# A change to a kernel

A Trainium2 kernel in raw Bass. Each change is traced through the code before it is run; then its result is given, and at the end why.

## The inputs

From the reference program:

~~~python
D_MODEL = 1024
BATCH = 1
SEQ = 256
DEPTH = 2
GRID_W = 64
CTX_LEN = 256
ATT_HEADS = 8
ATT_KV_HEADS = 2
ATT_HEAD_DIM = 64
ATT_GROUP = ATT_HEADS // ATT_KV_HEADS
WINDOW = 128
ATT_BLOCK = 128
ATT_SPAN = ATT_BLOCK + 2 * WINDOW
ROPE_THETA = 10000.0
ML_HEADS = 4
ML_QK_DIM = 64
ML_V_DIM = 128
ML_CHUNK = 64
ML_CONV = 5
GATE_CAP = 15.0
ATT_WIDTH = ATT_HEADS * ATT_HEAD_DIM
ATT_KV_WIDTH = ATT_KV_HEADS * ATT_HEAD_DIM
ML_QK_WIDTH = ML_HEADS * ML_QK_DIM
ML_WIDTH = ML_HEADS * ML_V_DIM
ML_GATES = 4 * ML_HEADS
MIX_WIDTH = ATT_WIDTH + ML_WIDTH
SPLIT_SIZES = (ATT_WIDTH, ATT_KV_WIDTH, ATT_KV_WIDTH, ML_QK_WIDTH, ML_QK_WIDTH, ML_WIDTH, ML_WIDTH, ML_GATES)
IN_WIDTH = ATT_WIDTH + 2 * ATT_KV_WIDTH + 2 * ML_QK_WIDTH + 2 * ML_WIDTH + ML_GATES
FFN_DIM = 2816
N_EXPERTS = 8
TOP_K = 2
EPS = 1e-6
HEAD_DIM = 64
N_MIX_HEADS = D_MODEL // HEAD_DIM
CONV_WIDTH = D_MODEL // 4
CONV_GROUPS = CONV_WIDTH // HEAD_DIM
RET_HEADS = (N_MIX_HEADS - CONV_GROUPS) // 2
def setup_inputs(seed=0):
    out = dict(first_inputs(seed))
    for name, value in second_inputs(seed + 1).items():
        if name != "x":
            out[name + "_2"] = value
    return out
def setup_inputs(seed=0):
    import zlib
    import numpy as np
    out = dict(_drawn_inputs(seed))
    spreads = {}
    factors = {'norm1_g': 3.488,
     'norm2_g': 3.143,
     'conv_b': 7.092,
     'attn_sink': 8.0,
     'g_att': 5.706,
     'g_ml': 7.583,
     'b_router': 8.0,
     'rel_bias_2': 5.198}
    for name, (base, spread) in spreads.items():
        noise = np.random.default_rng([zlib.crc32(name.encode()), seed]).standard_normal(out[name].shape)
        drawn = base * np.exp(spread * noise) if base else spread * noise
        out[name] = jnp.asarray(drawn.astype(out[name].dtype))
    for name, factor in factors.items():
        out[name] = (out[name] * factor).astype(out[name].dtype)
    return out
~~~

## The kernel

This version passes the check below. Parts that the changes do not touch are left out, as marked.

~~~python
import math
import numpy as np
import concourse.bass as bass
from concourse import mybir
from contextlib import ExitStack
F32 = mybir.dt.float32
BF16 = mybir.dt.bfloat16
ALU = mybir.AluOpType
ACT = mybir.ActivationFunctionType
AX = mybir.AxisListType
RING = 7
SLOT = 2048
FF = 2816
NF = FF // 128
NEG = -1.0e30
EPS = 1e-6
LN_EPS = 1e-5
ALPHA = (2.0 * 2) ** 0.25
def param_layout():
    names = []
    for l in range(2):
        names += [(f"n1g{l}", 8), (f"n2g{l}", 8), (f"bmod{l}", 48), (f"cw{l}", 20), (f"cb{l}", 4),
                  (f"bg{l}", 1), (f"sink{l}", 8), (f"gatt{l}", 4), (f"gml{l}", 4)]
        names += [(f"cw2{l}", 6), (f"l1g{l}", 8), (f"l1b{l}", 8), (f"l2g{l}", 8), (f"l2b{l}", 8),
                  (f"fcw{l}", NF * 3)]
    names += [("cond", 16), ("br", 8), ("fg", 8), ("rel", 6), ("wr", 64)]
    at, out = 0, {}
    for n, w in names:
        out[n] = (at, w)
        at += w
    return out, at
def const_layout():
    names = [("I", 128), ("M1024", 128), ("M512", 128), ("M128", 128), ("M64", 128), ("R1", 128),
             ("SW", 128), ("R2", 128), ("cos1", 256), ("sin1", 256), ("cos2", 256), ("sin2", 256),
             ("sel", 16), ("eh", 512), ("den", 16), ("mf", 128), ("mb", 128), ("dec", 1536),
             ("oh", 384), ("cm", 256), ("pref", 8), ("e8", 1024)]
    at, out = 0, {}
    for n, w in names:
        out[n] = (at, w)
        at += w
    return out, at
def constants():
    lay, n = const_layout()
    C = np.zeros((128, n), np.float32)
    def put(name, a):
        o, w = lay[name]
        C[:a.shape[0], o:o + w] = a.reshape(a.shape[0], w)
    p = np.arange(128)
    put("I", np.eye(128, dtype=np.float32))
    put("M1024", np.full((128, 128), 1 / 1024))
    put("M512", np.full((128, 128), 1 / 512))
    put("M128", np.full((128, 128), 1 / 128))
    put("M64", np.where(p[:, None] // 64 == p[None] // 64, 1 / 64, 0))
    def rot(half):
        R = np.zeros((128, 128))
        for m in range(128):
            if m % (2 * half) < half:
                R[m + half, m] = -1
            else:
                R[m - half, m] = 1
        return R
    put("R1", rot(16))
    put("R2", rot(32))
    put("SW", np.eye(128)[(p + 64) % 128])
    t = np.arange(256)
    inv1 = np.float32(10000.0) ** (-np.arange(16, dtype=np.float32) / np.float32(16))
    row = (t // 64).astype(np.float32)
    col = (t % 64).astype(np.float32)
    inv2 = np.float32(10000.0) ** (-np.arange(0, 64, 2, dtype=np.float32) / np.float32(64))
    a1 = np.zeros((128, 256), np.float32)
    a2 = np.zeros((128, 256), np.float32)
    for q in range(128):
        d = q % 64
# ... lines 74 to 78 left out
    put("sin2", np.sin(a2))
    sel = np.zeros((16, 4, 4))
    for g in range(4):
        for h in range(4):
            sel[4 * g + h, g, h] = 15.0
    put("sel", sel)
    eh = np.zeros((4, 4, 128))
    den = np.zeros((128, 4, 4))
    for h in range(4):
        eh[h, h] = 1
        den[:, h, h] = 1
    put("eh", eh)
    put("den", den)
    put("mf", np.where(p[:, None] > p[None], NEG, 0))
    put("mb", np.where(p[:, None] < p[None], NEG, 0))
    dec = np.zeros((128, 6, 256))
    diff = t[None] - p[:, None]
    for h in range(6):
        g = np.log(np.float32(1.0 - 2.0 ** (-5.0 - h)))
        dec[:, h] = np.where(diff >= 0, np.exp(np.maximum(diff, 0) * g), 0)
    put("dec", dec)
    oh = np.zeros((32, 384))
    for j in range(384):
        n = 255 - j
        if n < 0:
            continue
        if n < 16:
            b = n
        else:
            b = min(16 + int(np.float32(np.log(np.float32(n / 16))) / np.float32(math.log(8.0)) * 16), 31)
        oh[b, j] = 1
    put("oh", oh)
    k = np.arange(256)
    put("cm", np.where(k[None] - 128 > p[:, None], NEG, 0))
    put("pref", np.broadcast_to(8.0 - np.arange(8), (128, 8)))
    e8 = np.zeros((8, 8, 128))
    for e in range(8):
        e8[e, e] = 1
    put("e8", e8)
    B = np.zeros((128, 384), np.float32)
    B[:, :128] = np.eye(128)
    B[:, 128:256] = np.where(p[None] > p[:, None], NEG, 0)
    B[:, 256:384] = np.where(p[None] < p[:, None], NEG, 0)
    return C, B
class Op:
    def __init__(self, fn, after, sem=None, val=0):
        self.fn, self.sem, self.val = fn, sem, val
        self.after = []
        self.marked = False
        self.dma = sem is not None
        self.wait(*after)
    def wait(self, *after):
        for a in after:
            if isinstance(a, (list, tuple)):
                self.wait(*a)
            elif a is not None:
                a.marked = True
                self.after.append(a)
class Queue:
    def __init__(self, sem):
        self.sem, self.ops, self.pending = sem, [], []
    def do(self, fn, *after):
        op = Op(fn, after)
        op.wait(*self.pending)
        self.pending = []
        self.ops.append(op)
        return op
    def dma(self, fn, sem, val, *after):
        op = Op(fn, after, sem, val)
        op.wait(*self.pending)
        self.pending = []
        self.ops.append(op)
        return op
    def number(self):
        n = 0
        for op in self.ops:
            if op.marked and not op.dma:
                n += 1
                op.sem, op.val = self.sem, n
    def emit(self, e):
        seen = {}
        for op in self.ops:
            need = {}
            for a in op.after:
                k = id(a.sem)
                if a.val > need.get(k, (None, 0))[1]:
                    need[k] = (a.sem, a.val)
            for k, (s, v) in need.items():
                if seen.get(k, 0) < v:
                    seen[k] = v
                    e.wait_ge(s, v)
            ins = op.fn(e)
            if op.dma:
                ins.then_inc(op.sem, 16)
            elif op.marked:
                ins.then_inc(op.sem, 1)
class Slot:
    def __init__(self, n):
        self.n, self.used, self.load, self.last = n, 0, None, None
class Seg:
    def __init__(self, slot, off, w):
        self.slot, self.off, self.w = slot, off, w
class Program:
    pass
def record():
    return []
def build(nc, np_cols, nc_cols, finish_plan):
# ... lines 186 to 188 left out
    with ctx:
        def sb(name, cols, dt=F32):
            return ctx.enter_context(nc.sbuf_tensor(name, [128, cols], dt))
        def sem(name):
            return ctx.enter_context(nc.semaphore(name))
        PE, DV, AC, GP, SP = (Queue(sem(f"s_{x}")) for x in ("pe", "dve", "act", "pool", "sp"))
        s_ring = [sem(f"s_ring{i}") for i in range(RING)]
        s_par, s_out = sem("s_par"), sem("s_out")
        x_in = nc.dram_tensor("in_x", [128, 8 * 512], F32, kind="ExternalInput").ap()
        p_in = nc.dram_tensor("in_p", [128, np_cols], F32, kind="ExternalInput").ap()
        c_in = nc.dram_tensor("in_c", [128, nc_cols], F32, kind="ExternalInput").ap()
        b_in = nc.dram_tensor("in_b", [128, 384], F32, kind="ExternalInput").ap()
        out_d = nc.dram_tensor("out_y", [128, 8 * 256], F32, kind="ExternalOutput").ap()
        scratch = nc.dram_tensor("bias_scratch", [6, 128, 384], F32, kind="Internal").ap()
        ring = sb("ring", RING * SLOT)
        PR = sb("params", np_cols)
        CS = sb("consts", nc_cols)
        CB = sb("constb", 384, BF16)
        XT = sb("XT", 8 * 512)
        HT = sb("HT", 8 * 512)
        BIAS = sb("BIAS", 6 * 256)
        MOD = sb("MOD", 96)
        MS = sb("MS", 32)
        small = sb("small", 256)
        arena = sb("arena", 18800)
        banks = [ctx.enter_context(nc.psum_tensor(f"bank{i}", [128, 512], F32)) for i in range(8)]
        players, _ = param_layout()
        clay, _ = const_layout()
        def par(name, i=0, w=1, rows=128):
            o = players[name][0] + i
            return PR[0:rows, o:o + w]
        def con(name, i=0, w=None, rows=128):
            o, full = clay[name]
            w = full if w is None else w
            return CS[0:rows, o + i:o + i + w]
        def view(t, off, *dims):
            n = 1
            for d in dims:
                n *= d
            a = t[:, off:off + n]
            if len(dims) == 1:
                return a
            names = "abcd"[:len(dims)]
            return a.rearrange(f"p ({' '.join(names)}) -> p {' '.join(names)}",
                               **{names[i]: dims[i] for i in range(len(dims))})
        X = view(XT, 0, 8, 512)
        H = view(HT, 0, 8, 512)
        def seg(key, idx, r0, c0, w):
            if not stream or stream[-1].used + w > SLOT:
                s = Slot(len(stream))
                n = s.n
                dst = ring[:, (n % RING) * SLOT:(n % RING + 1) * SLOT]
                s.load = Op(lambda e, n=n, dst=dst: e.dma_start(dst, W["w"][n]), (),
                            s_ring[n % RING], 16 * (n // RING + 1))
                stream.append(s)
            s = stream[-1]
            g = Seg(s, s.used, w)
            plan.append((key, idx, r0, c0, w, s.n, s.used))
            s.used += w
            return g
        def wap(g, c=0, w=None):
            w = g.w if w is None else w
            o = (g.slot.n % RING) * SLOT + g.off + c
            return ring[:, o:o + w]
        W = {}
        free = [(b, []) for b in range(8)]
        def take():
            b, toks = free.pop(0)
            PE.pending += toks
            return b
        def give(b, *toks):
            free.append((b, list(toks)))
        def mm(out, lhsT, rhs, start, stop, *after, segs=()):
            op = PE.do(lambda e: e.matmul(out, lhsT, rhs, start=start, stop=stop,
                                          skip_group_check=True), *after)
            for g in segs:
                op.wait(g.slot.load)
                g.slot.last = op
            return op
        def tr(out, in_, *after):
            return PE.do(lambda e: e.transpose(out, in_, con("I")), *after)
        def act(out, in_, func, *after, bias=0.0, scale=1.0, accum=None):
            if accum is None:
                return AC.do(lambda e: e.activation(out, in_, func, bias=bias, scale=scale), *after)
            return AC.do(lambda e: e.activation(out, in_, func, bias=bias, scale=scale, accum_out=accum),
                         *after)
        def copy(q, out, in_, *after):
            if q is AC:
                return AC.do(lambda e: e.copy(out, in_), *after)
            return q.do(lambda e: e.tensor_copy(out, in_), *after)
        def tt(out, a, b, op, *after, q=None):
            return (q or DV).do(lambda e: e.tensor_tensor(out, a, b, op), *after)
        def ts(out, a, s1, s2, op0, op1, *after, q=None):
            if s2 is None:
                return (q or DV).do(lambda e: e.tensor_scalar(out, a, s1, None, op0), *after)
            return (q or DV).do(lambda e: e.tensor_scalar(out, a, s1, s2, op0, op1), *after)
        def stt(out, a, s, b, op0, op1, *after):
            return DV.do(lambda e: e.scalar_tensor_tensor(out=out, in0=a, scalar=s, in1=b, op0=op0,
                                                          op1=op1), *after)
        def recip(out, a, *after):
            return DV.do(lambda e: e.reciprocal(out, a), *after)
        def barrier():
            last = [q.ops[-1] for q in (PE, DV, AC, GP) if q.ops]
            for q in (PE, DV, AC, GP):
                q.pending += last
        par_n = [0]
        def load(dst, src, q=None):
            par_n[0] += 16
            return (q or AC).dma(lambda e: e.dma_start(dst, src), s_par, par_n[0])
        loads = [load(PR[:, :], p_in), load(XT[:, :], x_in), load(CS[:, :], c_in)]
        bstage = view(arena, 0, 384)
        loads.append(load(bstage, b_in))
        for q in (PE, DV, AC, GP):
            q.pending += loads
# ... lines 303 to 306 left out
        BI = view(BIAS, 0, 6, 256)
        oh = con("oh", rows=32)
# ... lines 309 to 320 left out
        cm = con("cm")
# ... lines 322 to 340 left out
        def mod_gain(l, name, chunk, *after):
            md = view(MOD, 0, 48, 2)
            ms = view(MS, 0 if name == "n1g" else 16, 8, 2)
            g = par(f"{name}{l}", 0, 8)
            return stt(ms, md[:, 8 * chunk:8 * chunk + 8, :], 1.0,
                       g.unsqueeze(2).to_broadcast([128, 8, 2]), ALU.add, ALU.mult, *after)
        SQ = view(arena, 17264, 2, 512)
        RS = view(arena, 18288, 512)
        sq_free = [None, None]
        def stats(src, nblk, n, mat, eps, *after):
            b = take()
            for k in range(nblk):
                s = act(SQ[:, k % 2, 0:n], src(k), ACT.Square, sq_free[k % 2], *after)
                m = mm(banks[b][:, 0:n], mat, SQ[:, k % 2, 0:n], k == 0, k == nblk - 1, s)
                sq_free[k % 2] = m
            r = RS[:, 0:n]
            o = ts(r, banks[b][:, 0:n], eps, None, ALU.add, None, m)
            give(b, o)
            o = recip(r, r, o)
            return act(r, r, ACT.Sqrt, o)
        def adaln(name, shift, t0, *after):
# ... lines 362 to 375 left out
            return out
        def gemm(key, idx, c0, rhs, n, nk=8, M=128, after=None):
            b = take()
            for k in range(nk):
                g = seg(key, idx, 128 * k, c0, M)
                op = mm(banks[b][0:M, 0:n], wap(g), rhs(k), k == 0, k == nk - 1,
                        after[k] if after else None, segs=[g])
            return b, op
        def gemm_tok(key, idx, c0, w, lhs, toks, after=None):
            gs = [seg(key, idx, 128 * k, c0, w) for k in range(8)]
            for tb in toks:
                b = take()
                for k in range(8):
                    op = mm(banks[b][:, 0:w], lhs(k, tb), wap(gs[k]), k == 0, k == 7,
                            after[k] if after else None, segs=[gs[k]])
                yield tb, b, op
# ... lines 392 to 412 left out
        for l in range(2):
# ... lines 414 to 420 left out
            Q = view(arena, 0, 4, 512)
            KZ = view(arena, 2048, 4, 512)
            V_A = view(arena, 4096, 4, 128)
            OM = view(arena, 4608, 4, 512)
            QM = view(arena, 6656, 2, 512)
            KMZ = view(arena, 7680, 4, 512)
            V_M = view(arena, 9728, 4, 512)
            CP = view(arena, 11776, 4, 520)
            GR = view(arena, 13856, 512)
            TMP = view(arena, 14368, 2, 512)
# ... lines 431 to 434 left out
            tmp_free = [None, None]
            def rope(dst, src_ready, q_ap, i, R, cos, sin, w=256):
                b = take()
                m = mm(banks[b][:, 0:w], con(R), q_ap, True, True, src_ready)
                a = tt(TMP[:, i % 2, 0:w], banks[b][:, 0:w], con(sin), ALU.mult, m, tmp_free[i % 2])
                give(b, a)
                c = tt(dst, q_ap, con(cos), ALU.mult, a)
                d = tt(dst, dst, TMP[:, i % 2, 0:w], ALU.add, c)
                tmp_free[i % 2] = d
                return d
# ... lines 445 to 451 left out
            KA = TMP
            b, op = gemm("w_in", (l,), 512, lambda k: H[:, k, :], 512, after=ht)
            KF = view(arena, 15392, 512)
            KSW = view(arena, 15904, 512)
# ... lines 456 to 533 left out
            AT = H
            PB = view(arena, 11776, 2, 512)
            PT = view(arena, 14368, 2, 4, 256)
# ... lines 537 to 541 left out
            def scores(i):
                h, c, qb = tiles[i]
                nk = 512 if c else 256
                b = take()
                q0 = 256 * c + 128 * qb
                j = 2 * (h // 4) + h % 2
                op = mm(banks[b][:, 0:nk], Q[:, h // 2, q0:q0 + 128], KZ[:, j, 0:nk], True, not c)
                if c:
                    lo = 384 if qb == 0 else 256
                    op = mm(banks[b][:, lo:lo + 128], IB, WM0 if qb == 0 else WM1, False, True)
                score_of[i] = (b, op)
            obank = {}
            scores(0)
            for i, (h, c, qb) in enumerate(tiles):
# ... lines 556 to 559 left out
                P = PB[:, i % 2, 0:128 * nkb]
# ... lines 561 to 585 left out
            ROW = view(arena, 0, 2, 512)
            LF = view(arena, 1024, 2, 512)
            BC = view(arena, 2048, 2, 512)
            MX = view(arena, 3072, 2, 512)
            MLN = view(arena, 11776, 2, 4, 512)[:, :, :, :]
            WD = view(arena, 15872, 2, 512)
            SWD = [view(arena, 0, 2048)]
# ... lines 593 to 607 left out
            def scan(out, a, c, init, o0, o1, *after):
                return DV.do(lambda e: e.tensor_tensor_scan(out, a, c, init, o0, o1), *after)
# ... lines 610 to 629 left out
            UC = small[:, 128:160]
            uc = copy(DV, UC, banks[b][:, 0:32], m)
            give(b, uc)
            MR = view(arena, 4096, 2, 512)
# ... lines 634 to 650 left out
            NUM = MLN
            NB = [view(arena, 4096, 512), view(arena, 5120 - 512 + 0, 512)]
            WT = view(arena, 15872, 2, 512)
            ST = view(arena, 4608 - 4608, 1)
            SWT = view(arena, 5120 - 5120, 1)
            wt_free = [None, None]
            SWR = view(HT, 2048, 4, 512)
# ... lines 658 to 746 left out
            def residual(b, op, m, chunk, lo):
                toks = []
                for c, (u_, v_) in ((0, (256, 512)), (1, (0, 256))):
                    if u_ < lo:
                        continue
                    toks.append(stt(X[:, m, u_:v_], banks[b][:, u_ - lo:v_ - lo],
                                    md[:, 8 * chunk + m, c:c + 1], X[:, m, u_:v_], ALU.mult, ALU.add, op))
                give(b, toks)
                return toks
# ... lines 756 to 759 left out
            barrier()
            ht = adaln("n2g", 3, t0)
            if l == 0:
                G = view(arena, 0, NF, 512)
                AS = view(arena, 11264, 2, 512)
                as_free = [None, None]
                gt = []
                for m in range(NF):
                    ba, oa = gemm("ffn_w1", (0,), 128 * m, lambda k: H[:, k, :], 512, after=ht)
                    bb, ob_ = gemm("ffn_w3", (0,), 128 * m, lambda k: H[:, k, :], 512)
                    s = act(AS[:, m % 2, :], banks[ba][:, :], ACT.Silu, oa, as_free[m % 2])
                    give(ba, s)
                    o = tt(G[:, m, :], AS[:, m % 2, :], banks[bb][:, :], ALU.mult, s, ob_)
                    give(bb, o)
                    as_free[m % 2] = o
                    gt.append(o)
                for m in range(8):
                    b, op = gemm("ffn_w2", (0,), 128 * m, lambda k: G[:, k, :], 512, nk=NF, after=gt)
                    residual(b, op, m, 5, 0)
            else:
                LG = view(small, 0, 2, 8)
                b = take()
                wr = view(PR, players["wr"][0], 8, 8)
                for tb in range(2):
                    for k in range(8):
                        m = mm(banks[b][:, 8 * tb:8 * tb + 8], H[:, k, 256 + 128 * tb:384 + 128 * tb],
                               wr[:, k, :], k == 0, k == 7, ht[k])
                bro = par("br", 0, 8).unsqueeze(1).to_broadcast([128, 2, 8])
                o = tt(LG, banks[b][:, 0:16].rearrange("p (t e) -> p t e", e=8), bro, ALU.add, m)
                give(b, o)
                rt = view(small, 16, 13, 2, 8)
                pref = con("pref").unsqueeze(1).to_broadcast([128, 2, 8])
                def top(src, oneh, val, tmp, *after):
                    o = DV.do(lambda e: e.tensor_reduce(val[:, :, 0:1], src, AX.X, ALU.max), *after)
                    o = tt(tmp, src, val[:, :, 0:1].to_broadcast([128, 2, 8]), ALU.is_equal, o)
                    o = tt(tmp, tmp, pref, ALU.mult, o)
                    o2 = DV.do(lambda e: e.tensor_reduce(val[:, :, 1:2], tmp, AX.X, ALU.max), o)
                    return tt(oneh, tmp, val[:, :, 1:2].to_broadcast([128, 2, 8]), ALU.is_equal, o2)
                oh1, oh2, v1, v2, tm, l2 = (rt[:, i] for i in range(6))
                o1 = top(LG, oh1, v1, tm, o)
                o = stt(l2, oh1, -3.0e38, LG, ALU.mult, ALU.add, o1)
                o2 = top(l2, oh2, v2, tm, o)
                wv = rt[:, 6]
                o = tt(wv[:, :, 0:1], v2[:, :, 0:1], v1[:, :, 0:1], ALU.subtract, o2)
                o = act(wv[:, :, 1:2], wv[:, :, 0:1], ACT.Exp, o)
                o = ts(wv[:, :, 2:3], wv[:, :, 1:2], 1.0, None, ALU.add, None, o)
                o = recip(wv[:, :, 3:4], wv[:, :, 2:3], o)
                o = tt(wv[:, :, 4:5], wv[:, :, 1:2], wv[:, :, 3:4], ALU.mult, o)
                o = tt(oh1, oh1, wv[:, :, 3:4].to_broadcast([128, 2, 8]), ALU.mult, o)
                o = tt(oh2, oh2, wv[:, :, 4:5].to_broadcast([128, 2, 8]), ALU.mult, o)
                cw = rt[:, 7]
                o = tt(cw, oh1, oh2, ALU.add, o)
                CR = view(arena, 13000, 256)
                CE = view(arena, 13312, 8, 256)
                zr = GP.do(lambda e: e.memset(CR, 0.0))
                b = take()
                for tb in range(2):
                    m = mm(banks[b][0:8, 128 * tb:128 * tb + 128], cw[:, tb, :], con("I"), True, True, o)
                cr = copy(DV, CR[0:8, :], banks[b][0:8, 0:256], m, zr)
                give(b, cr)
                for e_ in range(8):
                    b = take()
                    m = mm(banks[b][:, 0:256], con("e8", 128 * e_, 128), CR, True, True, cr)
                    ce = copy(AC, CE[:, e_, :], banks[b][:, 0:256], m)
                    give(b, ce)
                G = view(arena, 0, 2, NF, 256)
                AS = view(arena, 11264, 2, 512)
                as_free = [None, None]
                g_free = [None, None]
                yb = [take() for _ in range(4)]
                n = 0
                for e_ in range(8):
                    gt = []
                    for m in range(NF):
                        ba = take()
                        for key, c0 in (("exp_w1", 0), ("exp_w3", 256)):
                            for k in range(8):
                                g = seg(key, (0, e_), 128 * k, 128 * m, 128)
                                op = mm(banks[ba][:, c0:c0 + 256], wap(g), H[:, k, 256:512],
                                        k == 0, k == 7, ht[k], segs=[g])
                        a_ = AS[:, n % 2, 0:256]
                        s = act(a_, banks[ba][:, 0:256], ACT.Silu, op, as_free[n % 2])
                        t_ = AS[:, n % 2, 256:512]
                        o = tt(t_, a_, banks[ba][:, 256:512], ALU.mult, s)
                        give(ba, o)
                        gg = G[:, e_ % 2, m, :]
                        o = tt(gg, t_, CE[:, e_, :], ALU.mult, o, ce, g_free[e_ % 2])
                        as_free[n % 2] = o
                        gt.append(o)
                        n += 1
                    for m in range(8):
                        dst = banks[yb[m // 2]][:, 256 * (m % 2):256 * (m % 2) + 256]
                        for k in range(NF):
                            g = seg("exp_w2", (0, e_), 128 * k, 128 * m, 128)
                            op = mm(dst, wap(g), G[:, e_ % 2, k, :],
                                    e_ == 0 and k == 0 and m % 2 == 0, e_ == 7 and k == NF - 1,
                                    gt[k], segs=[g])
                    g_free[e_ % 2] = op
                for m in range(8):
                    o = stt(X[:, m, xs], banks[yb[m // 2]][:, 256 * (m % 2):256 * (m % 2) + 256],
                            md[:, 40 + m, 0:1], X[:, m, xs], ALU.mult, ALU.add, op)
                    if m % 2:
                        give(yb[m // 2], o)
            barrier()
        xs = slice(256, 512)
        r = stats(lambda k: X[:, k, xs], 8, 256, con("M1024"), EPS)
        for k in range(8):
            stt(X[:, k, xs], X[:, k, xs], par("fg", k), RS[:, 0:256], ALU.mult, ALU.mult, r)
        barrier()
        def layer_norm(gname, bname):
            b = take()
            for k in range(8):
                m = mm(banks[b][:, 0:256], con("M1024"), X[:, k, xs], k == 0, k == 7)
            mu = SQ[:, 1, 256:512]
            c = copy(DV, mu, banks[b][:, 0:256], m)
            give(b, c)
            sub = [tt(X[:, k, xs], X[:, k, xs], mu, ALU.subtract, c) for k in range(8)]
            b = take()
            for k in range(8):
                s = act(H[:, k, 0:256], X[:, k, xs], ACT.Square, sub[k])
                m = mm(banks[b][:, 0:256], con("M1024"), H[:, k, 0:256], k == 0, k == 7, s)
            r = RS[:, 0:256]
            o = ts(r, banks[b][:, 0:256], LN_EPS, None, ALU.add, None, m)
            give(b, o)
            o = recip(r, r, o)
            o = act(r, r, ACT.Sqrt, o)
            for k in range(8):
                o2 = stt(X[:, k, xs], X[:, k, xs], par(gname, k), r, ALU.mult, ALU.mult, o)
                act(X[:, k, xs], X[:, k, xs], ACT.Identity, o2, bias=par(bname, k))
            barrier()
        for l in range(2):
            RQ = view(arena, 0, 3, 256)
            RK = view(arena, 768, 6, 256)
            RV = view(arena, 2304, 2, 384)
            RG = view(arena, 3072, 3, 256)
            MQ = view(arena, 3840, 3, 256)
            MK = view(arena, 4608, 6, 256)
            MV = view(arena, 6144, 2, 384)
            CBb = view(arena, 6912, 2, 256)
            CC = view(arena, 7424, 2, 256)
            ZC = view(arena, 7936, 2, 260)
            TMP = view(arena, 8456, 2, 256)
            RO = view(arena, 8968, 3, 256)
            PB = view(arena, 9736, 2, 256)
            PT = view(arena, 10248, 2, 2, 256)
            SWR = view(arena, 11272, 4, 256)
            MM_ = view(arena, 12296, 2, 256)
            TK = view(arena, 12808, 3, 256)
            z1 = GP.do(lambda e: e.memset(arena[:, 768:2304], 0.0))
            z2 = GP.do(lambda e: e.memset(arena[:, 4608:6144], 0.0))
            z3 = GP.do(lambda e: e.memset(arena[:, 7936:8456], 0.0))
# ... lines 911 to 913 left out
            tmp_free = [None, None]
            def rotary(dst, q_ap, ready, i):
                b = take()
                m = mm(banks[b][:, 0:256], con("R2"), q_ap, True, True, ready)
                a = tt(TMP[:, i % 2, :], banks[b][:, 0:256], con("sin2"), ALU.mult, m, tmp_free[i % 2])
                give(b, a)
                c = tt(q_ap, q_ap, con("cos2"), ALU.mult, a)
                toks = []
                for d_, r0, r1 in dst:
                    toks.append(tt(d_, q_ap[r0:r1, :], TMP[r0:r1, i % 2, :], ALU.add, c))
                tmp_free[i % 2] = toks
                return toks
# ... lines 926 to 983 left out
            CAT = view(HT, 0, 8, 256)
# ... lines 985 to 1020 left out
            SS = view(arena, 13600, 2, 256)
# ... lines 1022 to 1025 left out
            def scores2(i):
                h, qb = tiles[i]
                nk = 128 * (qb + 1)
                b = take()
                op = mm(banks[b][:, 0:nk], MQ[:, h // 2, 128 * qb:128 * qb + 128], MK[:, h, 0:nk], True, True)
                sc[i] = (b, op)
            scores2(0)
            for i, (h, qb) in enumerate(tiles):
# ... lines 1034 to 1037 left out
                S_ = SS[:, i % 2, 0:nk]
# ... lines 1039 to 1070 left out
            G = view(arena, 0, NF, 256)
            AP_ = view(arena, 5632, 2, 258)
            AC_ = view(arena, 6148, 2, 256)
            zp = GP.do(lambda e: e.memset(arena[:, 5632:6148], 0.0))
            ap_free = [None, None]
            ac_free = [None, None]
            gt = []
            for m_ in range(NF):
                b = take()
                for c0, f0 in ((0, 0), (256, FF)):
                    for k in range(8):
                        g = seg("w_up_2", (l,), 128 * k, f0 + 128 * m_, 128)
                        op = mm(banks[b][:, c0:c0 + 256], wap(g), X[:, k, xs], k == 0, k == 7, segs=[g])
                i = m_ % 2
                c = copy(AC, AP_[:, i, 2:258], banks[b][:, 0:256], op, zp, ap_free[i])
                y = AC_[:, i, :]
                o = ts(y, AP_[:, i, 0:256], par(f"fcw{l}", 3 * m_), None, ALU.mult, None, c, ac_free[i])
                for j in range(1, 3):
                    o = stt(y, AP_[:, i, j:j + 256], par(f"fcw{l}", 3 * m_ + j), y, ALU.mult, ALU.add, o)
                ap_free[i] = o
                s = act(y, y, ACT.Gelu, o)
                o = tt(G[:, m_, :], y, banks[b][:, 256:512], ALU.mult, s)
                give(b, o)
                ac_free[i] = o
                gt.append(o)
            for m_ in range(8):
                b, op = gemm("w_down_2", (l,), 128 * m_, lambda k: G[:, k, :], 256, nk=NF, after=gt)
                o = stt(X[:, m_, xs], X[:, m_, xs], ALPHA, banks[b][:, 0:256], ALU.mult, ALU.add, op)
                give(b, o)
            barrier()
            layer_norm(f"l2g{l}", f"l2b{l}")
        out_v = out_d.rearrange("p (k t) -> p k t", k=8)
        AC.dma(lambda e: e.dma_start(out_v, X[:, :, xs]), s_out, 16)
        stored = AC.ops[-1]
        nslots = len(stream)
        W["w"] = nc.dram_tensor("in_w", [nslots, 128, SLOT], F32, kind="ExternalInput").ap()
        for s in stream:
            if s.n >= RING:
                s.load.wait(stream[s.n - RING].last)
            SP.ops.append(s.load)
        for q in (PE, DV, AC, GP, SP):
            q.number()
        block = ctx.enter_context(nc.Block())
        @block.sync
        def _(e):
            SP.emit(e)
        @block.tensor
        def _(e):
            PE.emit(e)
        @block.vector
        def _(e):
            DV.emit(e)
        @block.scalar
        def _(e):
            AC.emit(e)
            e.wait_ge(s_out, 16)
        @block.gpsimd
        def _(e):
            GP.emit(e)
    return plan, nslots
def pack_params(I):
    lay, n = param_layout()
    P = np.zeros((128, n), np.float32)
    def put(name, a):
        o, w = lay[name]
        P[:a.shape[0], o:o + w] = a.reshape(a.shape[0], w)
    def cols(v):
        return np.asarray(v).reshape(-1, 128).T
    def cols_k(v):
        v = np.asarray(v)
        return v.reshape(v.shape[0], -1, 128).transpose(2, 1, 0).reshape(128, -1)
    for l in range(2):
        put(f"n1g{l}", cols(I["norm1_g"][l]))
        put(f"n2g{l}", cols(I["norm2_g"][l]))
        put(f"bmod{l}", cols(I["b_mod"][l]))
        put(f"cw{l}", cols_k(I["conv_w"][l]))
        put(f"cb{l}", cols(I["conv_b"][l]))
        put(f"bg{l}", I["b_gates"][l].reshape(16, 1))
        put(f"sink{l}", np.broadcast_to(I["attn_sink"][l], (128, 8)))
        put(f"gatt{l}", cols(I["g_att"][l]))
        put(f"gml{l}", cols(I["g_ml"][l]))
# ... lines 1152 to 1157 left out
    put("cond", np.stack([cols(I["c"][0]), cols(I["c_ctx"])], axis=2))
    put("br", np.broadcast_to(I["b_router"][0], (128, 8)))
    put("fg", cols(I["final_g"]))
    put("rel", I["rel_bias_2"])
    put("wr", I["w_router"][0].reshape(8, 128, 8).transpose(1, 0, 2))
    return P
def kernel(**inputs):
    import concourse.bacc as _bacc
    from concourse.bass_utils import run_bass_kernel_spmd as _run
    I = {k: np.ascontiguousarray(v) for k, v in inputs.items()}
# ... lines 1168 to 1170 left out
    for key, idx, r0, c0, w, n, off in plan:
# ... lines 1172 to 1175 left out
    C, B = constants()
# ... lines 1177 to 1181 left out
~~~

## The check

Each version is built for the chip and then run in the instruction-level simulator with its race detector on. The run must end, and the outputs must be finite and agree with the reference within bounds. A version can fail by a data race, a semaphore race, a deadlock, NaN or inf, wrong values, a read of memory that it has not written, or a refusal by the build. The simulator fills memory that was never written with NaN and refuses most reads of bytes that still belong to an earlier tile. The race detector takes semaphore waits and drains, with what follows from them, as order. Queue order serves between TensorE's matmuls and transposes, except in the row-tile case below; on another engine it does not order a compute instruction's write after an earlier compute instruction's read, whatever the distance. It also counts as data races, when nothing orders them, two engines on one PSUM bank and 32-partition quadrant, reads included; two matmuls from different row tiles of one tiling mode into one bank and quadrant; and two Pool instructions in which different Q7 cores both read or both write the same 16 partitions, the cores being counted from each operand's start partition. A wait on an engine's compute instruction covers its earlier compute instructions. Most reads of SBUF or PSUM bytes last written under another tensor's name are refused, padding included.

## Change 1, to the kernel above

~~~diff
--- before.py
+++ after.py
@@ -33,7 +33,7 @@
     names = [("I", 128), ("M1024", 128), ("M512", 128), ("M128", 128), ("M64", 128), ("R1", 128),
              ("SW", 128), ("R2", 128), ("cos1", 256), ("sin1", 256), ("cos2", 256), ("sin2", 256),
              ("sel", 16), ("eh", 512), ("den", 16), ("mf", 128), ("mb", 128), ("dec", 1536),
-             ("oh", 384), ("cm", 256), ("pref", 8), ("e8", 1024)]
+             ("oh", 384), ("cm", 256), ("pref", 8), ("tri", 128), ("one", 128), ("iota", 256)]
     at, out = 0, {}
     for n, w in names:
         out[n] = (at, w)
@@ -111,10 +111,9 @@
     k = np.arange(256)
     put("cm", np.where(k[None] - 128 > p[:, None], NEG, 0))
     put("pref", np.broadcast_to(8.0 - np.arange(8), (128, 8)))
-    e8 = np.zeros((8, 8, 128))
-    for e in range(8):
-        e8[e, e] = 1
-    put("e8", e8)
+    put("tri", np.where(p[:, None] <= p[None], 1, 0))
+    put("one", np.ones((128, 128)))
+    put("iota", np.broadcast_to(np.arange(256), (128, 256)))
     B = np.zeros((128, 384), np.float32)
     B[:, :128] = np.eye(128)
     B[:, 128:256] = np.where(p[None] > p[:, None], NEG, 0)
@@ -125,6 +124,7 @@
         self.fn, self.sem, self.val = fn, sem, val
         self.after = []
         self.marked = False
+        self.case = None
         self.dma = sem is not None
         self.wait(*after)
     def wait(self, *after):
@@ -137,8 +137,9 @@
 class Queue:
     def __init__(self, sem):
         self.sem, self.ops, self.pending = sem, [], []
-    def do(self, fn, *after):
+    def do(self, fn, *after, case=None):
         op = Op(fn, after)
+        op.case = case
         op.wait(*self.pending)
         self.pending = []
         self.ops.append(op)
@@ -155,9 +156,26 @@
             if op.marked and not op.dma:
                 n += 1
                 op.sem, op.val = self.sem, n
-    def emit(self, e):
+    def emit(self, e, wide_test=None):
         seen = {}
-        for op in self.ops:
+        at = 0
+        while at < len(self.ops):
+            case = self.ops[at].case
+            end = at
+            while end < len(self.ops) and self.ops[end].case == case:
+                end += 1
+            run = self.ops[at:end]
+            at = end
+            if case is None:
+                self.emit_run(e, run, seen)
+                continue
+            other = dict(seen)
+            with e.If(wide_test(e, case)):
+                self.emit_run(e, run, other, True)
+            with e.Else():
+                self.emit_run(e, run, seen, False)
+    def emit_run(self, e, run, seen, *form):
+        for op in run:
             need = {}
             for a in op.after:
                 k = id(a.sem)
@@ -167,7 +185,7 @@
                 if seen.get(k, 0) < v:
                     seen[k] = v
                     e.wait_ge(s, v)
-            ins = op.fn(e)
+            ins = op.fn(e, *form)
             if op.dma:
                 ins.then_inc(op.sem, 16)
             elif op.marked:
@@ -210,6 +228,7 @@
         MOD = sb("MOD", 96)
         MS = sb("MS", 32)
         small = sb("small", 256)
+        CNT = sb("CNT", 8, mybir.dt.int32)
         arena = sb("arena", 18800)
         banks = [ctx.enter_context(nc.psum_tensor(f"bank{i}", [128, 512], F32)) for i in range(8)]
         players, _ = param_layout()
@@ -251,6 +270,7 @@
             o = (g.slot.n % RING) * SLOT + g.off + c
             return ring[:, o:o + w]
         W = {}
+        counts = {}
         free = [(b, []) for b in range(8)]
         def take():
             b, toks = free.pop(0)
@@ -799,8 +819,10 @@
                 o1 = top(LG, oh1, v1, tm, o)
                 o = stt(l2, oh1, -3.0e38, LG, ALU.mult, ALU.add, o1)
                 o2 = top(l2, oh2, v2, tm, o)
+                sel = rt[:, 8]
+                osel = tt(sel, oh1, oh2, ALU.add, o2)
                 wv = rt[:, 6]
-                o = tt(wv[:, :, 0:1], v2[:, :, 0:1], v1[:, :, 0:1], ALU.subtract, o2)
+                o = tt(wv[:, :, 0:1], v2[:, :, 0:1], v1[:, :, 0:1], ALU.subtract, osel)
                 o = act(wv[:, :, 1:2], wv[:, :, 0:1], ACT.Exp, o)
                 o = ts(wv[:, :, 2:3], wv[:, :, 1:2], 1.0, None, ALU.add, None, o)
                 o = recip(wv[:, :, 3:4], wv[:, :, 2:3], o)
@@ -808,26 +830,105 @@
                 o = tt(oh1, oh1, wv[:, :, 3:4].to_broadcast([128, 2, 8]), ALU.mult, o)
                 o = tt(oh2, oh2, wv[:, :, 4:5].to_broadcast([128, 2, 8]), ALU.mult, o)
                 cw = rt[:, 7]
-                o = tt(cw, oh1, oh2, ALU.add, o)
-                CR = view(arena, 13000, 256)
-                CE = view(arena, 13312, 8, 256)
-                zr = GP.do(lambda e: e.memset(CR, 0.0))
+                ocw = tt(cw, oh1, oh2, ALU.add, o)
+                tri, ones = con("tri"), con("one")
                 b = take()
+                mm(banks[b][:, 0:8], tri, sel[:, 0, :], True, True, osel)
+                mm(banks[b][:, 8:16], ones, sel[:, 0, :], True, False)
+                mm(banks[b][:, 8:16], tri, sel[:, 1, :], False, True)
+                mm(banks[b][0:1, 16:24], ones[:, 0:1], sel[:, 0, :], True, False)
+                m = mm(banks[b][0:1, 16:24], ones[:, 0:1], sel[:, 1, :], False, True)
+                pos = rt[:, 9]
+                o = tt(pos, banks[b][:, 0:16].rearrange("p (t e) -> p t e", e=8), sel, ALU.mult, m, osel)
+                opos = ts(pos, pos, -1.0, None, ALU.add, None, o)
+                ocnt = copy(DV, CNT[0:1, :], banks[b][0:1, 16:24], m)
+                give(b, o, ocnt)
+                def load_counts(e):
+                    for i in range(8):
+                        counts[i] = e.value_load(CNT[0:1, i:i + 1], min_val=0, max_val=256)
+                PE.do(load_counts, ocnt)
+                HTOK = view(arena, 0, 2, 1024)
+                HG = view(arena, 2048, 8, 256)
+                G = view(arena, 4096, NF, 256)
+                YS = view(arena, 9728, 2, 1024)
+                YA = view(arena, 11776, 8, 256)
+                AS = view(arena, 13824, 2, 256)
+                PK = view(arena, 14336, 2, 256)
+                PW = view(arena, 14848, 2, 256)
+                SC = view(arena, 15360, 2, 256)
+                htok = []
                 for tb in range(2):
-                    m = mm(banks[b][0:8, 128 * tb:128 * tb + 128], cw[:, tb, :], con("I"), True, True, o)
-                cr = copy(DV, CR[0:8, :], banks[b][0:8, 0:256], m, zr)
-                give(b, cr)
-                for e_ in range(8):
+                    for hf in range(2):
+                        b = take()
+                        for k in range(4):
+                            m = tr(banks[b][:, 128 * k:128 * k + 128],
+                                   H[:, 4 * hf + k, 256 + 128 * tb:384 + 128 * tb], ht[4 * hf + k])
+                        c = copy(AC if hf else DV, HTOK[:, tb, 512 * hf:512 * hf + 512], banks[b][:, :], m)
+                        give(b, c)
+                        htok.append(c)
+                free_of = {"pk": None, "pw": None, "sc": None, "hg": None, "g": None, "ys": None}
+                as_free = [None, None]
+                def pick(e_):
+                    for tb in range(2):
+                        o = ts(PK[:, tb, :], con("iota"), pos[:, tb, e_:e_ + 1], None, ALU.is_equal, None,
+                               opos, free_of["pk"])
+                    bs = [take() for _ in range(4)]
+                    outs = []
+                    for d in range(8):
+                        def go(e, wide, d=d):
+                            n = 256 if wide else 128
+                            dst = banks[bs[d // 2]][:, 256 * (d % 2):256 * (d % 2) + n]
+                            for tb in range(2):
+                                i = e.matmul(dst, HTOK[:, tb, 128 * d:128 * d + 128], PK[:, tb, 0:n],
+                                             start=tb == 0, stop=tb == 1, skip_group_check=True)
+                            return i
+                        m = PE.do(go, o, htok, case=e_)
+                        if d % 2:
+                            c = copy(AC if d % 4 == 1 else DV, HG[:, d - 1:d + 1, :],
+                                     banks[bs[d // 2]][:, :].rearrange("p (d n) -> p d n", d=2), m, free_of["hg"])
+                            give(bs[d // 2], c)
+                            outs += [c, c]
+                    free_of["pk"] = m
+                    return outs
+                def spread_ready(e_):
+                    for tb in range(2):
+                        o = ts(PW[:, tb, :], con("iota"), pos[:, tb, e_:e_ + 1], cw[:, tb, e_:e_ + 1],
+                               ALU.is_equal, ALU.mult, opos, ocw, free_of["pw"])
                     b = take()
-                    m = mm(banks[b][:, 0:256], con("e8", 128 * e_, 128), CR, True, True, cr)
-                    ce = copy(AC, CE[:, e_, :], banks[b][:, 0:256], m)
-                    give(b, ce)
-                G = view(arena, 0, 2, NF, 256)
-                AS = view(arena, 11264, 2, 512)
-                as_free = [None, None]
-                g_free = [None, None]
-                yb = [take() for _ in range(4)]
+                    for sbk in range(2):
+                        for tb in range(2):
+                            dst = banks[b][:, 256 * sbk + 128 * tb:256 * sbk + 128 * tb + 128]
+                            src = PW[:, tb, 128 * sbk:128 * sbk + 128]
+                            m = PE.do(lambda e, wide, dst=dst, src=src: e.transpose(dst, src, con("I")), o,
+                                      case=e_)
+                    free_of["pw"] = m
+                    c = copy(AC, SC, banks[b][:, :].rearrange("p (s t) -> p s t", s=2), m, free_of["sc"])
+                    give(b, c)
+                    return c
+                def spread(e_, ys, sc):
+                    for q in range(4):
+                        b = take()
+                        def go(e, wide, q=q, b=b):
+                            for d in (2 * q, 2 * q + 1):
+                                dst = banks[b][:, 256 * (d % 2):256 * (d % 2) + 256]
+                                for sbk in range(2 if wide else 1):
+                                    i = e.matmul(dst, YS[:, sbk, 128 * d:128 * d + 128], SC[:, sbk, :],
+                                                 start=sbk == 0, stop=sbk == (1 if wide else 0),
+                                                 skip_group_check=True)
+                            return i
+                        m = PE.do(go, ys, sc, case=e_)
+                        ya = YA[:, 2 * q:2 * q + 2, :]
+                        src = banks[b][:, :].rearrange("p (d n) -> p d n", d=2)
+                        if e_ == 0:
+                            o = copy(DV, ya, src, m)
+                        else:
+                            o = tt(ya, ya, src, ALU.add, m)
+                        give(b, o)
+                    free_of["ys"] = free_of["sc"] = m
+                    return o
                 n = 0
+                late = None
+                hg = pick(0)
                 for e_ in range(8):
                     gt = []
                     for m in range(NF):
@@ -835,31 +936,49 @@
                         for key, c0 in (("exp_w1", 0), ("exp_w3", 256)):
                             for k in range(8):
                                 g = seg(key, (0, e_), 128 * k, 128 * m, 128)
-                                op = mm(banks[ba][:, c0:c0 + 256], wap(g), H[:, k, 256:512],
-                                        k == 0, k == 7, ht[k], segs=[g])
-                        a_ = AS[:, n % 2, 0:256]
-                        s = act(a_, banks[ba][:, 0:256], ACT.Silu, op, as_free[n % 2])
-                        t_ = AS[:, n % 2, 256:512]
-                        o = tt(t_, a_, banks[ba][:, 256:512], ALU.mult, s)
+                                def go(e, wide, ba=ba, c0=c0, g=g, k=k):
+                                    w = 256 if wide else 128
+                                    return e.matmul(banks[ba][:, c0:c0 + w], wap(g), HG[:, k, 0:w],
+                                                    start=k == 0, stop=k == 7, skip_group_check=True)
+                                op = PE.do(go, hg[k], g.slot.load, case=e_)
+                                g.slot.last = op
+                        s = act(AS[:, n % 2, :], banks[ba][:, 0:256], ACT.Silu, op, as_free[n % 2])
+                        o = tt(G[:, m, :], AS[:, n % 2, :], banks[ba][:, 256:512], ALU.mult, s, op,
+                               free_of["g"])
                         give(ba, o)
-                        gg = G[:, e_ % 2, m, :]
-                        o = tt(gg, t_, CE[:, e_, :], ALU.mult, o, ce, g_free[e_ % 2])
                         as_free[n % 2] = o
                         gt.append(o)
                         n += 1
-                    for m in range(8):
-                        dst = banks[yb[m // 2]][:, 256 * (m % 2):256 * (m % 2) + 256]
-                        for k in range(NF):
-                            g = seg("exp_w2", (0, e_), 128 * k, 128 * m, 128)
-                            op = mm(dst, wap(g), G[:, e_ % 2, k, :],
-                                    e_ == 0 and k == 0 and m % 2 == 0, e_ == 7 and k == NF - 1,
-                                    gt[k], segs=[g])
-                    g_free[e_ % 2] = op
+                        if m == 3 and late is not None:
+                            last_add = late()
+                            late = None
+                    free_of["hg"] = op
+                    sc = spread_ready(e_)
+                    if e_ < 7:
+                        hg = pick(e_ + 1)
+                    yb = [take() for _ in range(4)]
+                    for k in range(NF):
+                        g = seg("exp_w2", (0, e_), 128 * k, 0, 1024)
+                        def go(e, wide, g=g, k=k, yb=yb, G=G):
+                            for sbk in ((1, 0) if wide else (0,)):
+                                for hf in range(2):
+                                    i = e.matmul(banks[yb[2 * sbk + hf]][:, :],
+                                                 G[:, k, 128 * sbk:128 * sbk + 128], wap(g, 512 * hf, 512),
+                                                 start=k == 0, stop=k == NF - 1, skip_group_check=True)
+                            return i
+                        op = PE.do(go, gt[k], g.slot.load, case=e_)
+                        g.slot.last = op
+                    free_of["g"] = op
+                    ys = []
+                    for i in range(4):
+                        c = copy(AC if i % 2 else DV, YS[:, i // 2, 512 * (i % 2):512 * (i % 2) + 512],
+                                 banks[yb[i]][:, :], op, free_of["ys"])
+                        give(yb[i], c)
+                        ys.append(c)
+                    late = lambda e_=e_, ys=ys, sc=sc: spread(e_, ys, sc)
+                last_add = late()
                 for m in range(8):
-                    o = stt(X[:, m, xs], banks[yb[m // 2]][:, 256 * (m % 2):256 * (m % 2) + 256],
-                            md[:, 40 + m, 0:1], X[:, m, xs], ALU.mult, ALU.add, op)
-                    if m % 2:
-                        give(yb[m // 2], o)
+                    stt(X[:, m, xs], YA[:, m, :], md[:, 40 + m, 0:1], X[:, m, xs], ALU.mult, ALU.add, last_add)
             barrier()
         xs = slice(256, 512)
         r = stats(lambda k: X[:, k, xs], 8, 256, con("M1024"), EPS)
@@ -1116,7 +1235,9 @@
             SP.emit(e)
         @block.tensor
         def _(e):
-            PE.emit(e)
+            def more_than_half(e, case):
+                return counts[case] > 128
+            PE.emit(e, more_than_half)
         @block.vector
         def _(e):
             DV.emit(e)
~~~

### Trace

1. Hunks in order.
- Constants: `e8` (1024 columns) goes; `tri`, `one`, `iota` (128+128+256) come.
- `Op.case`; `emit` groups runs of one case into If/Else, and `emit_run` passes `wide`.
- `CNT` [128, 8] int32; a `counts` dict.
- Router: `sel` in rt[8], `pos` in rt[9], counts into `CNT`, eight register loads on PE.
- `CR`, `CE` and their Pool memset go. `HTOK, HG, G, YS, YA, AS, PK, PW, SC` come in the arena, with `pick`, `spread_ready` and `spread`.
- Expert loop: matmuls of width 128 or 256; w2 taken in 1024-wide segments with tokens as output rows; X gets YA.
- `PE.emit(e, more_than_half)`.

2. Space. Constants shrink by 512 columns and CNT adds 32 bytes. Arena: HTOK 0–2048, HG –4096, G 4096+5632=9728, YS –11776, YA –13824, AS –14336, PK –14848, PW –15360, SC –15872. Nothing overlaps, and SQ starts at 17264. rt spans small 16–224, so rt[8] and rt[9] are 144–176. The `barrier()` before adaln separates these from older arena use. adaln is partly left out.

3. Ranks. `sel` is oh1+oh2 and is made before oh1 and oh2 are scaled, since the wv chain starts from `osel`. `tri` is 1 for p<=m, so columns 0:8 hold inclusive counts of block 0, and 8:16 hold ones·sel0 + tri·sel1. Does a start flag wipe a group that is still open? The Trainium skill says `first_mm` clears bits, not data, over the bank. The groups 0:8, 8:16 and 16:24 run one after the other, each finished before the next start. `pos = cum*sel - 1` gives -1 for unselected tokens, which iota never matches, and 0..count-1 otherwise. Small integers in fp32 are exact.

4. Counts. `ocnt` copies PSUM [0:1, 16:24] to int32 SBUF on DVE, a legal operand pair, and `PE.do(load_counts, ocnt)` waits on it before reading row 0. `load_counts` returns None; is it ever marked, so that `then_inc` meets None? Nothing takes it as a dependency, and it is not PE's last op at a barrier. It stays unmarked.

5. Emission. Each run is emitted twice, with `other = dict(seen)` for the wide branch and `seen` for the other. Both issue the same waits and the same increments, one per marked op on its last instruction, so later waits see equal values on either path. Can a run reach a function with the wrong arity? Cased ops take `(e, wide)`, the transpose lambda included; uncased ones take `(e)`. The closures run at the end of the build, so rebinding matters: G is rebound later but enters by `G=G`; `yb`, `d`, `b`, `g`, `k`, `ba`, `c0` are defaults, and `bs` is local to each pick call. HG, HTOK, PK, YS and SC are not rebound in the printed lines.

6. Narrow path, count <= 128. The matmuls write columns 0:128 and 256:384 of `ba`, but Silu reads 0:256 and DVE 256:512. What lies in 128:256 and 384:512? The skill says unwritten bytes in the zero region keep old data. Layer 0's FFN gemms used N=512 on 128 partitions over the rotating eight banks, so every byte has been written under the same bank tensor. The values are finite: layer 0's last residuals, later scores down to about -1e30, and so on. Silu of -1e30 tends to 0, and a moderate value times -1e30 does not overflow. Does the garbage reach a result? It lands in HG[:, k, 128:256], G[:, m, 128:256] and YS sbk 1. Narrow w1/w3 read HG 0:128, narrow w2 reads G 0:128, narrow spread reads sbk 0. A later wide expert rewrites all of these first. It stays unused.

7. Wide path. `ba` gets w1 k=0..7, then w3 k=0..7; w3's start clears bits of a finished half. In w2 each k writes four separate banks, with one start each at k=0 and no shared bank. The result is YS[slot, sbk, 512*hf], matching copy index i=2*sbk+hf. In spread, each d finishes sbk 0 and 1 before the next d starts. SC[s, sbk, t] comes from transposes into 256*sbk+128*tb. The sum is cw times the expert's row, as before.

8. Buffer reuse, experts 0, 1, 7. PK: pick(1) waits on pick(0)'s last matmul. HG: copies wait on `free_of["hg"]`, the last w3 matmul. G: the DVE write waits on `free_of["g"]`, the last w2 op. For expert 1 at m==3, `late()` runs spread(0) and sets `free_of["ys"]` and `["sc"]`; spread_ready(1) and the YS copies follow and wait on it. PW waits on its transposes. Expert 7's spread runs after the loop, before the X update.

9. YA on DVE: does a same-engine read follow a write with no semaphore? spread(1)'s add waits PE m, which waits ys(1), including DVE copies issued after spread(0)'s copies into YA, so a real wait covers it. The final stt waits on `last_add`, a DVE semaphore. DVE writing PK after its own reads is closed by PE waits.

10. pick takes 4 and gives them back, spread_ready 1, spread 1 for each q, yb 4, ba 1; the list holds 8 and does not empty in the expert loop. Takes put tokens on the next PE op, which is the first writer. PE, DVE and ACT follow one recorded order, so no cycle appears. Within `ba`, DVE waits on `s` before reading; in pick, each bank is read by one engine. No two engines meet.

11. Ring. w2 segments are 1024 wide, two per slot; w1/w3 take 45056 columns per expert. seg order equals PE use order, and `g.slot.last = op` is set each time, so slot n+7 waits properly. The host packing loop is partly left out; the plan carries w, and other keys already use varied widths.

12. The removed Pool memset only guarded CR. GP keeps its pending waits for its next op.

13. Weighing. No ordering or value fault was found. The riskiest new access is the full-width read after a narrow matmul, closed by banks written in layer 0 and by narrow consumers that use only the first 128. What remains open is the builder's treatment of `e.If`, `e.Else` and `value_load` on the tensor engine. The forecast is a pass.

Verdict before the run: it passes the check (chance of passing: 77 in 100).

### Result

The version passed the check.

## Why change 1 passed

A near version failed with a data race:

~~~text
RaceCondition: Single-core race (core 0)
READ(arena) without proper synchronization with prior op WRITE(arena) which is Activation instruction #501, but this READ is only synchronized with Activation instructions through #500.
Prior Instruction I-18958 : ACT TensorCopy wait:S[s_pe]>=596 out=[dt.float32@arena_set+2048:[[18800, 128], [1, 512]]] in=[dt.float32@bank7_set:[[512, 128], [1, 512]]]  update:S[s_act]++1
[cut]
~~~

From that version to this one:

~~~diff
--- before.py
+++ after.py
@@ -960,5 +960,5 @@
                     for k in range(NF):
                         g = seg("exp_w2", (0, e_), 128 * k, 0, 1024)
-                        def go(e, wide, g=g, k=k, yb=yb):
+                        def go(e, wide, g=g, k=k, yb=yb, G=G):
                             for sbk in ((1, 0) if wide else (0,)):
                                 for hf in range(2):
~~~

The easiest place to break is the second matmul of the expert, `G[:, k, 128 * sbk:128 * sbk + 128]` inside `go`. `emit` calls `go` only at the end of `build`. By then the same function has run `G = view(arena, 0, NF, 256)` for the last feed-forward, so the name `G` no longer means `view(arena, 4096, NF, 256)`. A Python closure looks a name up when it is called; that rule comes from the code's language. The default `G=G` freezes the view at arena column 4096, which is the one DVE writes and `gt[k]` covers.

The near version lacked only that default. Its matmuls read from column 0 upward: k = 0 to 7 in `HTOK`, k = 8 from column 2048, which is `HG`. The message names an ACT write of 512 columns at `arena_set+2048` from a bank, which fits `pick`'s copy for d = 1. The READ is not named; likely it is the w2 matmul of the expert before. `pick(e_ + 1)` is recorded just ahead of it. The w2 matmuls wait on `gt[k]`, the weight loads and, through `take`, the last readers of the four `yb` banks. The newest ACT instruction among these is the `SC` copy of `spread_ready(e_)`, recorded just before the d = 1 copy, which fits ACT #500 and not #501. Even ordered, it would multiply the wrong data (not run).

The other names that late functions use are bound as defaults or are not rebound in the printed lines.

On a chip. No chip run of this version is shown, and a pass in the simulator leaves that open.

The trace in hindsight. The forecast was right. Step 5 decided it: it noted that "G is rebound later but enters by `G=G`", which is exactly what the near version lacked. Step 9 has a slip: "DVE writing PK after its own reads" is false, since DVE only writes `PK`; the reads are PE matmuls, and `free_of["pk"]` covers them. Step 13 ranks the full-width read after a narrow matmul as riskiest; the near run shows the captured `G` was the sharper edge. The pass settles step 13's open doubt on `e.If`, `e.Else` and `value_load` on the tensor engine for this build and simulator. Steps 2 and 11 rest partly on left-out lines in adaln and the packing loop.

To carry over. When instructions are recorded as functions and emitted later, list every name each function body uses and check whether the enclosing function rebinds it before emission; a tile name reused for another view must be bound at recording time.
